# A change to a kernel

A Trainium2 kernel in raw Bass. Each change is traced through the code before it is run; then its result is given, and at the end why.

## The inputs

From the reference program:

~~~python
D_MODEL = 1024
BATCH = 1
SEQ = 256
DEPTH = 1
EPS = 1e-6
A_GROUPS = 8
A_GROUP_DIM = D_MODEL // A_GROUPS
A_WIDTH = A_GROUPS * A_GROUP_DIM
CHUNK = 128
B_HEADS = 8
B_HEAD_DIM = D_MODEL // 16
B_V_DIM = 2 * B_HEAD_DIM
QK_WIDTH = B_HEADS * 2 * B_HEAD_DIM
B_WIDTH = B_HEADS * B_V_DIM
Q_BLOCK = 128
IN_COLS = 2 * A_WIDTH + 2 * QK_WIDTH + B_WIDTH
N_GROUPS = 4
EXPERTS_PER_GROUP = 8
N_EXPERTS = N_GROUPS * EXPERTS_PER_GROUP
TOP_K = 2
D_EXPERT = D_MODEL // 4
MOE_BLOCK = 128
DEPTH_2 = 2
GRID_W = 64
CTX_LEN = 256
HEAD_DIM = 64
ATTN_W = D_MODEL // 2
N_Q_HEADS = ATTN_W // HEAD_DIM
N_KV_HEADS = N_Q_HEADS // 4
Q_PER_KV = N_Q_HEADS // N_KV_HEADS
KV_W = N_KV_HEADS * HEAD_DIM
POOL_W = D_MODEL // 4
POOL_WINDOWS = (2, 4, 8, 16)
N_POOL_GROUPS = len(POOL_WINDOWS)
POOL_GROUP_W = POOL_W // N_POOL_GROUPS
FFT_W = D_MODEL // 4
N_FFT_GROUPS = 4
FFT_GROUP_W = FFT_W // N_FFT_GROUPS
MIX_W = ATTN_W + POOL_W + FFT_W
IN_W = ATTN_W + 2 * KV_W + POOL_W + FFT_W
def setup_inputs(seed=0):
    out = dict(first_inputs(seed))
    for name, value in second_inputs(seed + 1).items():
        if name != "x":
            out[name + "_2"] = value
    return out
def setup_inputs(seed=0):
    import zlib
    import numpy as np
    out = dict(_drawn_inputs(seed))
    spreads = {}
    factors = {'v_norm_g': 14.325,
     'b_s': 8.96,
     'q_norm_g': 4.628,
     'k_norm_g': 3.259,
     'lambda_k1': 8.0,
     'lambda_q2': 8.0,
     'sub_norm_g': 12.29,
     'b_gate': 3.435,
     'b_rg': 31.397,
     'b_re': 17.588,
     'ctx_2': 4.879,
     'ada_b_2': 18.107,
     'q_gain_2': 40.918,
     'k_gain_2': 37.606,
     'pool_scale_2': 28.456,
     'norm2_g': 3.868,
     'c_ctx_2': 3.094,
     'ffn1_w_gu_2': 3.885,
     'ffn1_w_down_2': 3.96,
     'fft_w_2': 3.798,
     'ffn2_w_gu_2': 3.929,
     'ffn2_w_down_2': 3.912}
    for name, (base, spread) in spreads.items():
        noise = np.random.default_rng([zlib.crc32(name.encode()), seed]).standard_normal(out[name].shape)
        drawn = base * np.exp(spread * noise) if base else spread * noise
        out[name] = __import__('jax').numpy.asarray(drawn.astype(out[name].dtype))
    for name, factor in factors.items():
        out[name] = (out[name] * factor).astype(out[name].dtype)
    return out
~~~

## The kernel

This version passes the check below. Parts that the changes do not touch are left out, as marked.

~~~python
import math
from collections import Counter
from contextlib import ExitStack
from concourse import mybir
F32 = mybir.dt.float32
F32R = mybir.dt.float32r
ACT = mybir.ActivationFunctionType
ALU = mybir.AluOpType
AX = mybir.AxisListType.X
P = 128
D = 1024
KT = D // P
S = 256
TB = S // P
# ... lines 15 to 19 left out
LAYERS = 2
D_FF = ((8 * D // 3 + 127) // 128) * 128
FT_HALF = D_FF // P // 2
N_MOD = 9
MODT = N_MOD * KT
# ... lines 25 to 28 left out
HD = 64
# ... lines 30 to 34 left out
CHUNK = 2048
N1, N2, BG, VG, CV, PS, FG, SN, QN, KN, QG2, KG2, N_COLS = 0, 8, 16, 32, 40, 56, 60, 68, 69, 70, 71, 73, 75
IDENT, MEAN_D, MEAN_P, MEAN_HD, ROT, DUP0, DUP1, DFT_C, DFT_S, N_MATS = range(10)
# ... lines 38 to 60 left out
    def at(self, key, back=0):
        return self.n[key] - back
# ... lines 63 to 79 left out
def build(nc, a, out):
    ctx = ExitStack()
    with ctx:
# ... lines 83 to 93 left out
        XC = sb("XC", [P, KT, 2 * S])
        hH, hL = (sb(n, [P, KT, 2 * S], F32R) for n in ("hH", "hL"))
# ... lines 96 to 100 left out
        T = [sb(f"T{i}", [P, 512]) for i in range(6)]
        SQ = T[4:6]
        ACC = T[4]
        union_of = {"R0": cursor[0]}
        R = [sb(f"R{i}", [P, 512]) for i in range(2)]
        MATS = sb("MATS", [P, N_MATS, P])
        WR = sb("WR", [P, KT, N_GROUPS + N_EXPERTS])
        BR = sb("BR", [P, N_GROUPS + N_EXPERTS])
        PT = sb("PT", [P, N_COLS])
# ... lines 110 to 113 left out
        GQ = sb("GQ", [P, 2])
        ONE = sb("ONE", [P, 2])
        DESC = sb("DESC", [P, N_GROUPS + PER_GROUP])
        EPSC = sb("EPSC", [P, 1])
        SM, SM2 = sb("SM", [P, 32]), sb("SM2", [P, 32])
        SM3 = sb("SM3", [P, 16])
        union = cursor[0]
        def at(kb, name, shape, dt=F32):
            return nc.alloc_sbuf_tensor_at(name, shape, dt, offset=union + 1024 * kb)
        QK = at(0, "QK", [P, 2 * HEADS, S])
        MH, ML = at(0, "MH", [P, KT, S], F32R), at(8, "ML", [P, KT, S], F32R)
        VB = at(16, "VB", [P, TB, D])
        ZB = at(24, "ZB", [P, KT, S])
        VA = at(32, "VA", [P, TB, D])
        WST = at(40, "WST", [P, KT, P])
        BSB = at(44, "BSB", [P, KT, P])
        YAH, YAL = at(48, "YAH", [P, KT, S], F32R), at(56, "YAL", [P, KT, S], F32R)
        YBH, YBL = at(64, "YBH", [P, KT, S], F32R), at(72, "YBL", [P, KT, S], F32R)
        XS = at(48, "XS", [P, 2, TB, D])
# ... lines 133 to 139 stand in the diff
        MT = at(80, "MT", [P, MT_COLS])
        def in_raw(name, slot, offset, shape, dt=F32):
            n = 4
            for d in shape[1:]:
# ... lines 144 to 146 left out
        W2T = [in_raw(f"W2T{i}", i, 0, [P, 2, D]) for i in range(2)]
        W2T += [at(64 + 8 * i, f"W2T{2 + i}", [P, 2, D]) for i in range(2)]
# ... lines 149 to 196 left out
        HTH, HTL = hH[:, :, 0:S], hL[:, :, 0:S]
# ... lines 198 to 203 left out
        B = [ctx.enter_context(nc.psum_tensor(f"B{i}", [P, 512], F32)) for i in range(8)]
        raw_loaded = [sem(f"raw_loaded{i}") for i in range(RAW_SLOTS)]
        hi_done = [sem(f"hi_done{i}") for i in range(RAW_SLOTS)]
        lo_done = [sem(f"lo_done{i}") for i in range(RAW_SLOTS)]
        slot_used = [sem(f"slot_used{i}") for i in range(RAW_SLOTS)]
        ada_loaded = [sem(f"ada_loaded{i}") for i in range(4)]
        ada_used = [sem(f"ada_used{i}") for i in range(4)]
# ... lines 211 to 228 stand in the diff
        E = {n: sem(n) for n in names}
        dma_total = Counter()
        def mat(i):
            return MATS[:, i, :]
        def bank2(b):
            return B[b][:].rearrange("p (a n) -> p a n", a=2)
        def pair(x, j):
            return x[:, 2 * j:2 * j + 2, :].rearrange("p a n -> p (a n)")
        def attention_pairs(l):
            pairs = [(h, P * i, 0, 2 * S) for h in range(0, 8, 2) for i in range(TB)]
# ... lines 239 to 244 stand in the diff
        ADA_CHUNKS = range(8, 12)
        ADA_LATE = len(ADA_CHUNKS) + HEADS
        assert ADA_LATE + 4 + 2 == ADA_STEPS
        MIX_STEPS = 4
        def ada_beside(l, u):
            if l + 1 < LAYERS:
                last, left = len(attention_pairs(l)) + 1, ADA_STEPS - MIX_STEPS
                return {k * last // (left - 1): (l + 1) * ADA_STEPS + MIX_STEPS + k for k in range(left)}.get(u)
        def projection_order(l):
            return (0, 1, 2, 3, 4) if l + 1 < LAYERS else (0, 1, 3, 4, 2)
# ... lines 255 to 258 left out
        vectors = [(flat(a[name]).rearrange("(r p) -> r p", p=P), PA[c0:c0 + k, :])
                   for name, c0, k in (("norm1_g", N1, 8), ("norm2_g", N2, 8), ("b_gate", BG, 16), ("v_norm_g", VG, 8),
                                       ("c_2", CV, 8), ("c_ctx_2", CV + 8, 8), ("pool_scale_2", PS, 4),
                                       ("final_gain_2", FG, 8), ("sub_norm_g", SN, 1))]
        vectors += [(a[name][:, :], PA[c0:c0 + a[name].shape[0], half * HD:(half + 1) * HD])
# ... lines 264 to 269 stand in the diff
        block = ctx.enter_context(nc.Block())
        @block.sync
        def _(sp):
            t = Tally(sp)
            def chunk(first, second, words):
                s = t.take()
                if t.n[f"fill{s}"] > 1:
                    sp.wait_ge(slot_used[s], t.at(f"fill{s}", 1))
                h0 = words[0]
                sp.dma_start(RAW[s][:, 0:h0].rearrange("p (k n) -> p k n", n=first.shape[-1]), first)\
                    .then_inc(raw_loaded[s], 16)
                sp.dma_start(RAW[s][:, h0:h0 + words[1]].rearrange("p (k n) -> p k n", n=second.shape[-1]), second)\
# ... lines 282 to 285 left out
            def ffn(l, gu, down):
                g = a[gu][l].rearrange("(k p) (t h n) -> p k t h n", p=P, t=2, h=2)
                w = a[down][l].rearrange("(h k p) n -> p h k n", p=P, h=2)
                for half in range(2):
                    for j in range(FT_HALF):
                        if l == 0 and gu == "ffn1_w_gu_2" and half == 0 and j == 2:
                            sp.wait_ge(E["acc_done"], 1)
                        chunk(g[:, :, 0, half, j * P:(j + 1) * P], g[:, :, 1, half, j * P:(j + 1) * P], (1024, 1024))
                    for m, k0, ks in DOWN_CHUNKS:
                        mid, to = k0 + (ks + 1) // 2, k0 + ks
                        chunk(w[:, half, k0:mid, m * P:(m + 1) * P], w[:, half, mid:to, m * P:(m + 1) * P],
# ... lines 297 to 308 stand in the diff
                columns(w_in, 4 * D + 256 * c)
            for c in range(4):
                columns(w_in, D + 256 * c)
            for c in range(4):
# ... lines 313 to 316 left out
            def into(block, e):
                s = block % 4
                sp.dma_start(W13[s][:, 0], w1[:, e, :, :]).then_inc(w13_loaded[s], 16)
                sp.dma_start(W13[s][:, 1], w3[:, e, :, :]).then_inc(w13_loaded[s], 16)
            def out_of(block, e):
                s = block % 4
                sp.dma_start(W2T[s][:], w2[:, e, :, :]).then_inc(w2_loaded[s], 16)
            for c in range(4):
# ... lines 325 to 328 left out
                if c == 0:
                    sp.wait_ge(E["sc_read"], 2 * TB * HEADS)
                    sp.dma_start(MT[:], a["moe_tables"]).then_inc(E["tables_loaded"], 16)
                elif c == 1:
                    sp.wait_ge(E["pv_done"], HEADS)
                    sp.wait_ge(E["ya_ready"], 8)
                    into(0, 0)
                elif c == 2:
                    sp.wait_ge(E["zb_ready"], KT // 2)
# ... lines 338 to 340 left out
            sp.wait_ge(E["up_read"], 8)
            into(2, 2)
            sp.wait_ge(E["x_ready"], 4)
# ... lines 344 to 346 left out
            sp.wait_ge(ada_used[2], ADA_STEPS // 2)
            sp.wait_ge(ada_used[3], ADA_STEPS // 2)
# ... lines 349 to 351 left out
            for i in range(2, PAIRS):
                blocks = [b for b in (2 * i, 2 * i + 1) if b < BLOCKS]
                if blocks[-1] >= N_EXPERTS and len(expert) == N_EXPERTS:
                    sp.wait_ge(E["eid_ready"], 1)
                    expert += [sp.value_load(EIDI[0:1, j:j + 1], min_val=0, max_val=N_EXPERTS - 1) for j in range(EXTRA)]
                sp.wait_ge(E["main_done"], i - 1)
                for b in blocks:
                    into(b, expert[b])
                sp.wait_ge(E["y_done"], 2 * (i - 1))
                for b in blocks:
                    out_of(b, expert[b])
            sp.wait_ge(E["y_done"], 2 * (PAIRS - 1))
# ... lines 364 to 370 left out
            for j in range(4):
                half, blk = j // 2, j % 2
# ... lines 373 to 377 left out
        def _(pool):
# ... lines 379 to 382 left out
            def squares(tiles, n, fresh, c0=0):
                for k in range(tiles):
                    fresh(k)
                    x = XC[:, k, c0:c0 + n]
                    acc, sq = ACC[:, c0:c0 + n], R[1][:, c0:c0 + n]
                    ins = nc.gpsimd.tensor_tensor(acc if k == 0 else sq, x, x, ALU.mult)
                    if k > 0:
                        link(ins)
                        ins = nc.gpsimd.tensor_tensor(acc, acc, sq, ALU.add)
                    if k < tiles - 1:
                        link(ins)
                ins.then_inc(E["acc_ready"], 1)
# ... lines 395 to 405 left out
            def squares(tiles, fresh, c0):
                for k in range(tiles):
                    fresh(k)
                    ins = square_into(k, c0, S, k == 0)
                    if k < tiles - 1:
                        link(ins)
                ins.then_inc(E["acc_ready"], 1)
# ... lines 413 to 435 left out
            def ada_weights(l, i0, i1, first, wait):
                v = a["ada_w_2"][l].rearrange("(h k p) (i b n) -> p h k i b n", p=P, h=2, b=2, n=S)
                def two_steps(i, fresh, wait):
                    for k in range(2):
                        if k and wait:
                            wait()
                        for half in range(2):
                            place = 2 * k + half
                            if not fresh:
# ... lines 445 to 450 left out
                    for i in range(i0 + 1, i1):
                        two_steps(i, False, None)
            def inputs_used():
                pool.wait_ge(E["ws_done"], 2)
# ... lines 455 to 460 stand in the diff
            pool.dma_start(BSB[:].rearrange("p g t -> p (g t)"), flat(a["b_s"]).partition_broadcast(P))\
                .then_inc(E["misc_loaded"], 16)
            pool.dma_start(BR[:, 0:N_GROUPS], a["b_rg"][0].partition_broadcast(P)).then_inc(E["misc_loaded"], 16)
            pool.dma_start(BR[:, N_GROUPS:], a["b_re"][0].partition_broadcast(P)).then_inc(E["misc_loaded"], 16)
            pool.dma_start(WR[:, :, 0:N_GROUPS], a["w_rg"][0].rearrange("(k p) n -> p k n", p=P))\
                .then_inc(E["misc_loaded"], 16)
            pool.dma_start(WR[:, :, N_GROUPS:], a["w_re"][0].rearrange("(k p) n -> p k n", p=P))\
                .then_inc(E["misc_loaded"], 16)
            pool.dma_start(DESC[:], a["descending"].partition_broadcast(P)).then_inc(E["misc_loaded"], 16)
            pool.dma_start(ASEL[:], a["ada_select"]).then_inc(E["misc_loaded"], 16)
            dma_total["misc"] = 16 * 12
            pool.wait_ge(E["ws_loaded"], 16)
            nc.gpsimd.affine_select(out=WS[:], in_=WS[:], compare_op=ALU.is_ge, fill=0.0, base=0,
                                    pattern=[[0, KT], [-1, P]], channel_multiplier=1).then_inc(E["ws_masked"], 1)
            ada_weights(0, 0, ADA_LATE // 2, True, inputs_used)
            ada_weights(0, ADA_LATE // 2, ADA_STEPS // 2 - 1, False, yb_used)
            squares(KT - 1, by_pair, 0)
# ... lines 478 to 480 left out
            pool.dma_start(POOL[:], a["pool_mix"]).then_inc(E["mix_consts_loaded"], 16)
            pool.dma_start(DFT[:], a["dft"]).then_inc(E["mix_consts_loaded"], 16)
            pool.dma_start(TRIG[:], a["trig"]).then_inc(E["mix_consts_loaded"], 16)
            pool.dma_start(FW[:], a["fft_w_2"].rearrange("l (t p) n -> p l t n", p=P))\
                .then_inc(E["mix_consts_loaded"], 16)
            nc.gpsimd.memset(PWB[:], 0.0).then_inc(E["pwb_zero"], 1)
            pool.wait_ge(E["pwb_zero"], 1)
            for l in range(LAYERS):
                for g in range(4):
                    p0 = HD * (g % 2)
                    pool.dma_start(PWB[p0:p0 + HD, l, g // 2, p0:p0 + HD], a["pool_w_2"][l, g])\
                        .then_inc(E["mix_consts_loaded"], 16)
# ... lines 493 to 503 left out
        def _(ve):
            t = Tally(ve)
            V = nc.vector
            def link(ins):
                ins.then_inc(E["vec_step"], 1)
                ve.wait_ge(E["vec_step"], t.next("vec_step"))
            def got(name):
                ve.wait_ge(E[name], t.next(name))
            def products():
                s, n = t.use()
                ve.wait_ge(slot_used[s], n)
            def prep(words=CHUNK):
                s = t.take()
                ve.wait_ge(hi_done[s], t.next(f"split{s}"))
                V.tensor_tensor(LO[s][:, :words], RAW[s][:, :words], HI[t.hi[s]][:, :words].bitcast(F32),
                                ALU.subtract).then_inc(lo_done[s], 1)
            def split(hi, lo, x, done):
                link(V.tensor_copy(hi, x))
                V.tensor_tensor(lo, x, hi.bitcast(F32), ALU.subtract).then_inc(E[done], 1)
            def rstd(r):
                got("std_ready")
                link(V.reciprocal(r, r))
# ... lines 526 to 533 stand in the diff
            V.tensor_scalar(GQ[:, 0:1], PT[:, QN:QN + 1], HD ** -0.5, None, ALU.mult)
            V.tensor_scalar(GQ[:, 1:2], PT[:, SN:SN + 1], 1.0 - LAM_INIT, None, ALU.mult).then_inc(E["params_ready"], 1)
            def ada_read(n):
                l, tiles = n // ADA_STEPS, ADA_W // P
                m0 = n % ADA_STEPS * tiles
                got("ada_done")
                V.tensor_tensor(MOD[:, l, m0:m0 + tiles, :], B[7][:, 0:2 * tiles].rearrange("p (m v) -> p m v", v=2),
                                bc(ADB[:, l, m0:m0 + tiles], 2, [P, tiles, 2]), ALU.add).then_inc(E["mod_read"], 1)
            def ada_end(l):
                ada_read((l + 1) * ADA_STEPS - 1)
                ve.wait_ge(E["mod_read"], ADA_STEPS * (l + 1))
                for k in (1, 4, 7):
                    m = MOD[:, l, k * KT:(k + 1) * KT, :]
                    ins = V.tensor_scalar(m, m, 1.0, None, ALU.add)
                for k in (2, 8):
# ... lines 549 to 566 stand in the diff
                if 1 <= c <= 8:
                    r = R[(c - 1) % 2][:]
                    rstd(r)
                    gain = GQ[:, 0:1] if c - 1 < 4 else PT[:, KN:KN + 1]
                    V.scalar_tensor_tensor(pair(QK, c - 1), pair(QK, c - 1), gain, r, ALU.mult, ALU.mult)\
                        .then_inc(E["qk_ready"], 1)
                if c in ADA_CHUNKS[1:]:
                    ada_read(c - ADA_CHUNKS[1])
            ve.wait_ge(E["misc_loaded"], dma_total["misc"])
# ... lines 576 to 579 left out
            got("lam_exps")
            link(V.tensor_tensor(SM[:, 4:5], SM[:, 3:4], SM[:, 2:3], ALU.subtract))
# ... lines 582 to 584 left out
            for h in range(HEADS):
                sc = SC[h % 2]
                got("scores_done")
                for i in range(TB):
# ... lines 589 to 595 left out
                    ve.wait_ge(E["sc_read"], t.at("sc_read"))
# ... lines 597 to 600 left out
                ve.wait_ge(E["exp_ready"], t.next("exp_ready", TB))
# ... lines 602 to 611 left out
                if h < 4:
# ... lines 613 to 622 left out
                    else:
                        link(ins)
                        link(V.tensor_scalar(SM[:, 8:24], SM[:, 8:24], 1.0 / P, EPS, ALU.mult, ALU.add))
                        V.tensor_copy(R[0][:, 0:16], SM[:, 8:24]).then_inc(E["var_ready"], 1)
# ... lines 627 to 645 left out
                    V.tensor_tensor(T[2][:], B[4 + h % 2][:], pair(ZB, j), ALU.mult).then_inc(E["ya_ready"], 1)
# ... lines 647 to 729 left out
            def low(i):
                blk, half = i // 2, i % 2
                got("tok_ready")
                v = "p (j k) -> p k j"
                dst = slice(P * blk + HD * half, P * blk + HD * (half + 1))
# ... lines 735 to 921 left out
            def mixers(l):
# ... lines 923 to 930 left out
                for i in range(6):
# ... lines 932 to 944 left out
                    if i < 5:
                        w = n if i < 4 else 2 * S
                        rstd(R[i % 2][:, :w])
                        gain = PT[:, QG2 + l:QG2 + l + 1] if i < 4 else PT[:, KG2 + l:KG2 + l + 1]
# ... lines 949 to 1024 left out
        def _(act):
            t = Tally(act)
            A = nc.scalar
            def got(name):
                act.wait_ge(E[name], t.next(name))
# ... lines 1030 to 1038 left out
                return s
            def prep(words=CHUNK):
                s = take()
                A.activation(HI[t.hi[s]][:, :words], RAW[s][:, :words], ACT.Copy).then_inc(hi_done[s], 1)
# ... lines 1043 to 1089 stand in the diff
                if c == 0:
                    other_inputs()
                products()
                if c < 8:
                    A.activation(pair(QK, c), B[4 + c % 2][:], ACT.Copy)
                    A.activation(SQ[c % 2][:], B[4 + c % 2][:], ACT.Square).then_inc(E["sq_ready"], 1)
                else:
                    A.activation(VB[:, :, 256 * (c - 8):256 * (c - 7)], bank2(4 + c % 2), ACT.Copy)\
                        .then_inc(E["vb_ready"], 1)
                if 1 <= c <= 8:
                    if c >= 3:
                        act.wait_ge(E["qk_ready"], c - 2)
                    root(B[2 + (c - 1) % 2][:], R[(c - 1) % 2][:])
# ... lines 1103 to 1105 left out
            A.activation(SM[:, 2:4], SM[:, 0:2], ACT.Exp).then_inc(E["lam_exps"], 1)
            def head_probs(h):
                got("probT_done")
                A.activation(T[3][:, 0:3 * P], B[2][:, 0:3 * P], ACT.Copy).then_inc(E["probT_ready"], 1)
            def head_out(h):
                got("pv_done")
                A.activation(QK[:, h, :], B[3][:, 0:S], ACT.Copy).then_inc(E["o_ready"], 1)
            for h in range(HEADS):
                if h >= 1:
                    head_probs(h - 1)
                for i in range(TB):
                    got("max_ready")
                    for c in range(2):
                        col = 8 * (h % 2) + 4 * i + c
                        ins = A.activation(SC[h % 2][i][:, c, :], SC[h % 2][i][:, c, :], ACT.Exp,
                                           bias=SM3[:, col + 2:col + 3], accum_out=SM2[:, col:col + 1])
                    ins.then_inc(E["exp_ready"], 1)
# ... lines 1123 to 1126 left out
                if h < 4:
                    products()
                    A.activation(VA[:, :, 256 * h:256 * (h + 1)], bank2(4 + h % 2), ACT.Copy).then_inc(E["va_copied"], 1)
                else:
                    t.use()
                if h == 3:
                    got("var_ready")
                    A.activation(R[0][:, 0:16], R[0][:, 0:16], ACT.Sqrt).then_inc(E["std_ready"], 1)
            head_probs(HEADS - 1)
            head_out(HEADS - 1)
            act.wait_ge(E["mod_read"], ADA_LATE)
            act.wait_ge(E["o_ready"], HEADS)
            for j in range(4):
                A.activation(SQ[j % 2][:], pair(QK, j), ACT.Square).then_inc(E["sq_ready"], 1)
                if j >= 1:
                    if j >= 3:
                        act.wait_ge(E["yb_ready"], j - 2)
# ... lines 1144 to 1146 left out
            act.wait_ge(E["yb_ready"], 2)
# ... lines 1148 to 1179 left out
            for i in range(4):
                blk, half = i // 2, i % 2
# ... lines 1182 to 1259 left out
            def mixers(l):
                n = 2 * S if l + 1 < LAYERS else S
                sets = n // S
                for c in projection_order(l):
# ... lines 1264 to 1269 left out
                    elif c == 2:
                        A.activation(QQ[:, 4, :], B[4][:], ACT.Copy).then_inc(E["q_copied"], 1)
                        for kv in range(2):
                            src = B[5][:].rearrange("p (b n) -> p b n", b=4)[:, :, kv * HD:(kv + 1) * HD]
# ... lines 1274 to 1280 left out
                for i in range(6):
# ... lines 1282 to 1289 left out
                    if 1 <= i <= 2:
                        p = i - 1
                        for s in range(sets):
                            got("pool_done")
                            for g in range(2):
                                rows = slice(HD * g, HD * (g + 1))
# ... lines 1296 to 1320 left out
                for u in range(len(pairs) + 2):
                    if u < len(pairs):
                        h, q0, k0, nk = pairs[u]
                        got("max_ready")
                        for c in range(2):
                            i = (2 * u + c) % 4
                            A.activation(PROBS[i][:, :nk], B[SCORE_BANKS[(2 * u + c) % 3]][:, :nk], ACT.Exp,
                                         bias=SM[:, 12 + i:13 + i], scale=HD ** -0.5, accum_out=SM2[:, i:i + 1])\
# ... lines 1329 to 1333 left out
                    if 1 <= u <= len(pairs):
                        h, q0, k0, nk = pairs[u - 1]
                        got("probT_done")
                        for c in range(2):
                            A.activation(T[2 + c][:, :nk], B[2 + c][:, :nk], ACT.Copy).then_inc(E["probT_ready"], 1)
# ... lines 1339 to 1357 left out
            for j in range(4):
                got("fin_done")
                half, b = j // 2, j % 2
                A.activation(OUTB[:, b, 512 * half:512 * (half + 1)], B[1 + j][:], ACT.Copy).then_inc(E["outb_ready"], 1)
        @block.tensor
        def _(pe):
            t = Tally(pe)
            mm = nc.tensor.matmul
            release = {}
            def got(name):
                pe.wait_ge(E[name], t.next(name))
            def claim(b, reader, count=None):
                if b in release:
                    name, n = release[b]
                    pe.wait_ge(E[name], n)
                release[b] = (reader, count or t.next(reader))
# ... lines 1374 to 1379 left out
            def exact(o, wh, wl, xh, xl, first=True, last=True, **more):
                mm(o, wh, xh, start=first, stop=False, **more)
                mm(o, wh, xl, start=False, stop=False, **more)
                return mm(o, wl, xh, start=False, stop=last, **more)
# ... lines 1384 to 1394 left out
            def tokens(s, block, o, col=0, w=256):
                wh, wl = slot(s, k=KT)
                rows = slice(P * block, P * (block + 1))
                for k in range(KT):
# ... lines 1399 to 1412 stand in the diff
                mm(B[0][:, :n], mat(MEAN_D), ACC[:, :n], start=True, stop=False)
                got("sq_ready")
                mm(B[0][:, :n], mat(MEAN_D), SQ[1][:, :n], start=False, stop=True).then_inc(E["stats_done"], 1)
            def mean_of_half(v, b, acc, sq):
                claim(b, "std_ready")
# ... lines 1418 to 1420 left out
                mm(o, mat(MEAN_D), ACC[:, v * S:(v + 1) * S], start=True, stop=False)
                for i in range(KT - EVEN):
                    got("sq_ready")
                    ins = mm(o, mat(MEAN_D), sq[:, i * S:(i + 1) * S], start=False, stop=(i == KT - EVEN - 1))
                ins.then_inc(E["stats_done"], 1)
            def half_tile(b, v, wh, wl, xh, xl, fresh=None, beside=None):
                cols, last = slice(v * S, (v + 1) * S), len(wh) - 1
                for k in range(last + 1):
                    if fresh:
                        fresh(k)
# ... lines 1431 to 1433 left out
                return ins
            def stats(m, i, b, n=512):
                claim(b, "std_ready")
                got("sq_ready")
# ... lines 1438 to 1470 stand in the diff
                for m in range(ADA_W // P):
                    ins = mm(B[7][:, 2 * m:2 * m + 2], adt(n)[:, m * P:(m + 1) * P], ASEL[:],
                             start=True, stop=True)
                ins.then_inc(E["ada_done"], 1)
            def ada(n):
                if n % ADA_STEPS and n != ADA_LATE:
                    ada_finish(n - 1)
                claim(6, "ada_copied", n + 1)
                for half in range(2):
                    place = 2 * (n % 2) + half
                    pe.wait_ge(ada_loaded[place], 32 * (n // 2 + 1))
                    for j in range(COL_TILES):
                        ins = mm(bank2(6)[CT_W * j:CT_W * (j + 1)], CS[:, COL_TILES * half + j, :],
                                 ADW[n // ADA_STEPS][place][:, j],
                                 start=(half == 0), stop=(half == 1))
                    ins.then_inc(ada_used[place], 1)
            for c in range(12):
# ... lines 1488 to 1494 stand in the diff
                    claim(b, "vb_ready")
# ... lines 1496 to 1501 stand in the diff
                    pe.wait_ge(E["cs_ready"], 2)
                    pe.wait_ge(E["misc_loaded"], dma_total["misc"])
                if c in ADA_CHUNKS:
                    ada(c - ADA_CHUNKS[0])
            pe.wait_ge(E["qk_ready"], 8)
            pe.wait_ge(E["vb_ready"], 4)
            def head_probs(h):
                claim(2, "probT_ready", h + 1)
                got("prob_ready")
                sc = SC[h % 2]
                nc.tensor.transpose(B[2][:, 0:P], sc[0][:, 0, :], mat(IDENT))
                got("prob_ready")
                nc.tensor.transpose(B[2][:, P:2 * P], sc[1][:, 0, 0:P], mat(IDENT))
                nc.tensor.transpose(B[2][:, 2 * P:3 * P], sc[1][:, 0, P:S], mat(IDENT)).then_inc(E["probT_done"], 1)
            def head_out(h):
# ... lines 1517 to 1522 left out
                mm(B[3][:, P:S], v[:, 1, :], pT[:, 2 * P:3 * P], start=False, stop=True).then_inc(E["pv_done"], 1)
            for h in range(HEADS):
                for i in range(TB):
                    nk = P * (i + 1)
                    for c in range(2):
                        rows = slice(HD * c, HD * (c + 1))
# ... lines 1529 to 1532 left out
                ins.then_inc(E["scores_done"], 1)
# ... lines 1534 to 1549 left out
                if h == 3:
                    got("va_ready")
                    t.next("std_ready")
                    pe.wait_ge(E["wst_ready"], 2)
                    for g in range(KT):
# ... lines 1555 to 1559 left out
                        if g % 2:
                            ins.then_inc(E["z_done"], 1)
# ... lines 1562 to 1699 left out
            def into_ffn(order, stat):
# ... lines 1701 to 1704 left out
                for i, v in enumerate(order):
                    for j in range(2):
# ... lines 1707 to 1709 left out
                        for which in range(2):
# ... lines 1711 to 1715 left out
                            fresh = None
                            if b == 0:
                                def fresh(k, i=i):
                                    pe.wait_ge(E["h_ready"], base + KT * i + k + 1)
# ... lines 1720 to 1762 left out
            def mixers(l):
# ... lines 1764 to 1768 left out
                for v in range(sets):
                    for c in range(2):
# ... lines 1771 to 1773 left out
                        for m in range(2):
# ... lines 1775 to 1779 left out
                            fresh = None
                            if b == 0:
                                def fresh(k, v=v):
                                    pe.wait_ge(E["h_ready"], base + KT * v + k + 1)
# ... lines 1784 to 1867 left out
                for u in range(len(pairs) + 2):
                    if u < len(pairs):
# ... lines 1870 to 1873 left out
                        for c, b in enumerate(banks):
                            rows = slice(HD * c, HD * (c + 1))
# ... lines 1876 to 1944 left out
            for j in range(4):
                side, blk = j // 2, j % 2
# ... lines 1947 to 1956 left out
def constants():
    import numpy as np
    i = np.arange(P)
    mats = np.zeros((P, N_MATS, P))
# ... lines 1961 to 2024 left out
    got = run_bass_kernel_spmd(nc, [given], core_ids=[0])
    return got.results[0]["out"]
~~~

## The check

Each version is built for the chip and then run in the instruction-level simulator with its race detector on. The run must end, and the outputs must be finite and agree with the reference within bounds. A version can fail by a data race, a semaphore race, a deadlock, NaN or inf, wrong values, a read of memory that it has not written, or a refusal by the build. The simulator fills memory that was never written with NaN and refuses most reads of bytes that still belong to an earlier tile.

## Change 1, to the kernel above

~~~diff
--- before.py
+++ after.py
@@ -133,7 +133,7 @@
         WS = at(64, "WS", [P, KT, P])
         PA = at(68, "PA", [N_COLS, P])
         PB = at(69, "PB", [MODT, LAYERS, P])
-        HF1 = at(72, "HF1", [P, KT, S])
+        XN = at(72, "XN", [P, TB, D])
         ND = at(80, "ND", [P, TB, S])
         LV = at(82, "LV", [P, 4, HD])
         W13 = [at(kb, f"W13_{i}", [P, 2, KT, S]) for i, kb in enumerate((16, 32, 48, 0))]
@@ -211,18 +211,18 @@
         w13_loaded = [sem(f"w13_loaded{i}") for i in range(4)]
         w2_loaded = [sem(f"w2_loaded{i}") for i in range(4)]
         names = (
-            "x_loaded ctx_loaded rows_loaded ws_loaded mats_loaded misc_loaded mix_consts_loaded "
+            "xa_loaded xb_loaded gain_loaded ident_loaded ctx_loaded rows_loaded ws_loaded mats_loaded misc_loaded mix_consts_loaded "
             "tables_loaded out_stored "
-            "params_done x_done ws_done sq_used stats_done z_done scores_done probT_done pv_done "
+            "gain_done params_done xn_done x_done ws_done stats_done z_done scores_done probT_done pv_done "
             "logits_done tok_done rank_done base_done rows_done first_done second_done main_done turn_done y_done "
             "gate_done acc_done part_done rot_done dup_done pool_done "
             "pwb_done fftab_done fft_done yf_done fin_done ada_done "
-            "vec_step params_ready mod_read var_ready r_ready h_ready qk_ready vb_ready va_ready zb_ready ya_ready yb_ready "
+            "vec_step gain_ready xr_ready params_ready mod_read var_ready r_ready h_ready qk_ready vb_ready va_ready zb_ready ya_ready yb_ready "
             "lam_sums sc_read max_ready prob_ready up_read merged_ready logits_read top_ready m2_ready "
             "h2_ready assign_ready low_ready extra_ready slot_ready eid_ready diag_ready sel_ready selt_ready "
             "mid_ready second_ready turned_ready ylow_ready "
             "gated hid_ready x_ready xn_ready qn_ready q_ready mix_ready hf_done "
-            "ada_copied cs_ready x_copied wst_ready sq_ready std_ready va_copied lam_exps exp_ready probT_ready "
+            "xs_ready ada_copied cs_ready x_copied wst_ready sq_ready std_ready va_copied lam_exps exp_ready probT_ready "
             "o_ready gate_ready exp4_ready exp2_ready tok_ready rows_ready first_ready sil_ready yhigh_ready silu_ready hf_ready q_copied kd_ready v_ready pf_ready pm_ready "
             "ab_ready ft_ready mix_hi outb_ready "
             "pool_step ws_masked pwb_zero acc_ready").split()
@@ -239,6 +239,7 @@
             if l + 1 < LAYERS:
                 pairs += [(h, S + P * i, S, S) for h in range(0, 8, 2) for i in range(TB)]
             return pairs
+        X_BANKS = (6, 7, 1)
         MIX_BANKS = (0, 5)
         TOK_BANKS, ROW_BANKS = (3, 4, 5, 0), (1, 6)
         SCORE_BANKS, PROBS = (0, 1, 5), (T[0], T[1], T[4], T[5])
@@ -264,6 +265,7 @@
                     for name, c0 in (("q_norm_g", QN), ("k_norm_g", KN), ("q_gain_2", QG2), ("k_gain_2", KG2))
                     for half in range(2)]
         vectors.append((a["ada_b_2"].rearrange("l (r p) -> r l p", p=P), PB[:]))
+        gain, vectors = vectors[0], vectors[1:]
         dma_total["rows"] = 16 * len(vectors)
         def bc(x, dim, shape):
             return x.unsqueeze(dim).to_broadcast(shape)
@@ -297,12 +299,15 @@
                               ((mid - k0) * P, (to - mid) * P))
             x_v = a["x"][0].rearrange("(b p) d -> p b d", p=P)
             c_v = a["ctx_2"][0].rearrange("(b p) d -> p b d", p=P)
-            sp.dma_start(XS[:, 0], x_v).then_inc(E["x_loaded"], 16)
+            sp.dma_start(XS[:, 0, 0, :], x_v[:, 0, :]).then_inc(E["xa_loaded"], 16)
+            sp.dma_start(XS[:, 0, 1, :], x_v[:, 1, :]).then_inc(E["xb_loaded"], 16)
             w_in = a["w_in"][0]
             for c in range(8):
                 columns(w_in, 2 * D + 256 * c)
                 if c == 0:
-                    sp.wait_ge(E["rows_loaded"], dma_total["rows"])
+                    for row, dst in vectors:
+                        sp.dma_start(dst, row).then_inc(E["rows_loaded"], 16)
+                elif c == 1:
                     sp.dma_start(XS[:, 1], c_v).then_inc(E["ctx_loaded"], 16)
                     sp.dma_start(WS[:], a["w_s"][0].rearrange("g t s -> t g s")).then_inc(E["ws_loaded"], 16)
             for c in range(4):
@@ -455,6 +460,7 @@
                 pool.wait_ge(E["h_ready"], KT)
             def yb_used():
                 pool.wait_ge(E["merged_ready"], 4)
+            pool.wait_ge(E["xb_loaded"], 16)
             for i, name in enumerate(("lambda_q1", "lambda_k1", "lambda_q2", "lambda_k2")):
                 pool.dma_start(LV[:, i, :], a[name][0].partition_broadcast(P)).then_inc(E["misc_loaded"], 16)
             pool.dma_start(ND[:], a["neg_dist"]).then_inc(E["misc_loaded"], 16)
@@ -526,8 +532,24 @@
             V.memset(EPSC[:], EPS)
             V.memset(CS[:], 0.0).then_inc(E["silu_ready"], START["silu_ready"])
             V.memset(ONE[:], 1.0).then_inc(E["gated"], START["gated"])
+            got("gain_done")
+            V.tensor_copy(PT[:, N1:N1 + KT], B[7][:, 0:KT]).then_inc(E["gain_ready"], 1)
+            xr, xss = SM2[:, 0:TB], SM2[:, TB:2 * TB]
+            ve.wait_ge(E["xb_loaded"], 16)
+            V.scalar_tensor_tensor(XN[:, 1, :], XS[:, 0, 1, :], 1.0, XS[:, 0, 1, :], ALU.mult, ALU.mult,
+                                   accum_out=xss[:, 1:2]).then_inc(E["xs_ready"], 1)
+            ve.wait_ge(E["xs_ready"], 3)
+            V.reciprocal(xr, xss).then_inc(E["xr_ready"], 1)
+            ve.wait_ge(E["xr_ready"], 1)
+            V.tensor_scalar(XN[:, 1, :], XS[:, 0, 1, :], xr[:, 1:2], None, ALU.mult).then_inc(E["xr_ready"], 1)
+            prep()
+            ve.wait_ge(E["gain_ready"], 1)
+            for k in range(KT):
+                got("hf_ready")
+                V.scalar_tensor_tensor(hL[:, k, 0:S], bank2(k // 2)[:, k % 2, :], PT[:, N1 + k:N1 + k + 1],
+                                       hH[:, k, 0:S].bitcast(F32), ALU.mult, ALU.subtract).then_inc(E["h_ready"], 1)
             got("params_done")
-            V.tensor_copy(PT[:], B[0][:, 0:N_COLS])
+            V.tensor_copy(PT[:, KT:], B[0][:, KT:N_COLS])
             for l in range(LAYERS):
                 ins = V.tensor_copy(ADB[:, l, :], B[0][:, P + l * P:P + l * P + MODT])
             link(ins)
@@ -549,18 +571,6 @@
                     m = MOD[:, l, k * KT:(k + 1) * KT, :]
                     ins = V.tensor_scalar(m, m, 0.5, None, ALU.mult)
                 link(ins)
-            prep()
-            def norm_first(hf, gain):
-                rstd(R[0][:, :S])
-                for k in range(KT + 2):
-                    if k < KT:
-                        V.scalar_tensor_tensor(hf[:, k, :], XC[:, k, 0:S], PT[:, gain + k:gain + k + 1], R[0][:, :S],
-                                               ALU.mult, ALU.mult).then_inc(E["xn_ready"], 1)
-                    if k >= 2:
-                        got("hf_ready")
-                        V.tensor_tensor(hL[:, k - 2, 0:S], hf[:, k - 2, :], hH[:, k - 2, 0:S].bitcast(F32), ALU.subtract)\
-                            .then_inc(E["h_ready"], 1)
-            norm_first(HF1, N1)
             for c in range(12):
                 prep()
                 t.use()
@@ -1043,47 +1053,45 @@
             def root(mean, r):
                 got("stats_done")
                 A.activation(r, mean, ACT.Sqrt, bias=EPSC[:]).then_inc(E["std_ready"], 1)
-            def squares(fresh):
-                for k in range(KT):
-                    fresh(k)
-                    if k >= 2:
-                        got("sq_used")
-                    A.activation(SQ[k % 2][:, :S], XC[:, k, :S], ACT.Square).then_inc(E["sq_ready"], 1)
-            def first_high(hf):
-                for k in range(KT):
-                    got("xn_ready")
-                    A.activation(hH[:, k, 0:S], hf[:, k, :], ACT.Copy).then_inc(E["hf_ready"], 1)
             def last_square(n, residuals):
                 t.n["x_ready"] += residuals
                 act.wait_ge(E["x_ready"], t.n["x_ready"])
                 A.activation(SQ[1][:, :n], XC[:, KT - 1, :n], ACT.Square).then_inc(E["sq_ready"], 1)
                 root(B[0][:, :n], R[0][:, :n])
-            act.dma_start(MATS[:], a["mats"]).then_inc(E["mats_loaded"], 16)
-            for src, dst in vectors:
-                act.dma_start(dst, src).then_inc(E["rows_loaded"], 16)
-            def to_features(v):
-                for c in range(4):
-                    got("x_done")
-                    A.activation(XC[:, 2 * c:2 * c + 2, v * S:(v + 1) * S], bank2((4 * v + c + 1) % 8), ACT.Copy)\
-                        .then_inc(E["x_copied"], 1)
-            def from_start(k):
-                act.wait_ge(E["x_copied"], 4)
-            to_features(0)
+            act.dma_start(MATS[:, IDENT, :], a["mats"][:, IDENT, :]).then_inc(E["ident_loaded"], 16)
+            act.dma_start(gain[1], gain[0]).then_inc(E["gain_loaded"], 16)
+            act.dma_start(MATS[:, IDENT + 1:, :], a["mats"][:, IDENT + 1:, :]).then_inc(E["mats_loaded"], 16)
+            def to_features():
+                for v in (1, 0):
+                    for c in range(4):
+                        got("x_done")
+                        A.activation(XC[:, 2 * c:2 * c + 2, v * S:(v + 1) * S], bank2(X_BANKS[c % 3]), ACT.Copy)\
+                            .then_inc(E["x_copied"], 1)
+            act.wait_ge(E["xa_loaded"], 16)
+            A.activation(XN[:, 0, :], XS[:, 0, 0, :], ACT.Square, accum_out=SM2[:, TB:TB + 1]).then_inc(E["xs_ready"], 1)
+            act.wait_ge(E["xs_ready"], 2)
+            A.activation(SM2[:, TB:2 * TB], SM2[:, TB:2 * TB], ACT.Sqrt, bias=EPSC[:], scale=1.0 / D)\
+                .then_inc(E["xs_ready"], 1)
+            act.wait_ge(E["xr_ready"], 1)
+            A.activation(XN[:, 0, :], XS[:, 0, 0, :], ACT.Copy, scale=SM2[:, 0:1]).then_inc(E["xr_ready"], 1)
             prep()
-            squares(from_start)
-            root(B[0][:, :S], R[0][:, :S])
-            first_high(HF1)
+            act.wait_ge(E["gain_ready"], 1)
+            for k in range(KT):
+                if k % 2 == 0:
+                    got("xn_done")
+                A.activation(hH[:, k, 0:S], bank2(k // 2)[:, k % 2, :], ACT.Copy, scale=PT[:, N1 + k:N1 + k + 1])\
+                    .then_inc(E["hf_ready"], 1)
             def ada_copy(n):
                 act.wait_ge(ada_used[2 * (n % 2) + 1], n // 2 + 1)
                 A.activation(adt(n)[:], B[6][:], ACT.Copy).then_inc(E["ada_copied"], 1)
             def other_inputs():
-                to_features(1)
+                to_features()
                 got("params_ready")
                 for v in range(2):
                     A.activation(CS[:, :, v], PT[:, CV + v * KT:CV + (v + 1) * KT], ACT.Silu).then_inc(E["cs_ready"], 1)
                 for i in range(2):
                     got("ws_done")
-                    A.activation(WST[:, 4 * i:4 * i + 4, :].rearrange("p g t -> p (g t)"), B[1 + i][:], ACT.Copy)\
+                    A.activation(WST[:, 4 * i:4 * i + 4, :].rearrange("p g t -> p (g t)"), B[i][:], ACT.Copy)\
                         .then_inc(E["wst_ready"], 1)
             for c in range(12):
                 prep()
@@ -1399,14 +1407,6 @@
                     ins = exact(o, hH[:, k, rows], hL[:, k, rows], wh[:, k, col:col + w], wl[:, k, col:col + w],
                                 k == 0, k == KT - 1)
                 return ins
-            def mean_of_squares():
-                claim(0, "std_ready")
-                for k in range(KT):
-                    got("sq_ready")
-                    ins = mm(B[0][:, :S], mat(MEAN_D), SQ[k % 2][:, :S], start=(k == 0), stop=(k == KT - 1))
-                    if k < KT - 2:
-                        ins.then_inc(E["sq_used"], 1)
-                return ins
             def mean_of_sums(n):
                 claim(0, "std_ready")
                 got("acc_ready")
@@ -1438,33 +1438,42 @@
                 mm(B[b][:, :n], mat(m), SQ[i % 2][:, :n], start=True, stop=True).then_inc(E["stats_done"], 1)
             def wait_h(k):
                 got("h_ready")
-            pe.wait_ge(E["mats_loaded"], 16)
-            def to_features(v):
-                for c in range(4):
-                    b = (4 * v + c + 1) % 8
-                    claim(b, "x_copied")
-                    for m in range(2):
-                        for blk in range(TB):
-                            ins = nc.tensor.transpose(bank2(b)[:, m, blk * P:(blk + 1) * P],
-                                                      XS[:, v, blk, (2 * c + m) * P:(2 * c + m + 1) * P], mat(IDENT))
-                    ins.then_inc(E["x_done"], 1)
-            pe.wait_ge(E["x_loaded"], 16)
-            to_features(0)
-            pe.wait_ge(E["rows_loaded"], dma_total["rows"])
-            claim(0, "params_ready")
-            nc.tensor.transpose(B[0][:, 0:N_COLS], PA[:], mat(IDENT)[0:N_COLS, 0:N_COLS])
-            for l in range(LAYERS):
-                ins = nc.tensor.transpose(B[0][:, P + l * P:P + l * P + MODT], PB[:, l, :], mat(IDENT)[0:MODT, 0:MODT])
-            ins.then_inc(E["params_done"], 1)
-            mean_of_squares().then_inc(E["stats_done"], 1)
-            pe.wait_ge(E["ctx_loaded"], 16)
-            to_features(1)
-            pe.wait_ge(E["ws_masked"], 1)
-            for i in range(2):
-                claim(1 + i, "wst_ready")
-                for g in range(4):
-                    ins = nc.tensor.transpose(B[1 + i][:, g * P:(g + 1) * P], WS[:, 4 * i + g, :], mat(IDENT))
-                ins.then_inc(E["ws_done"], 1)
+            pe.wait_ge(E["ident_loaded"], 16)
+            pe.wait_ge(E["gain_loaded"], 16)
+            claim(7, "gain_ready")
+            nc.tensor.transpose(B[7][:, 0:KT], PA[N1:N1 + KT, :], mat(IDENT)[N1:N1 + KT, N1:N1 + KT])\
+                .then_inc(E["gain_done"], 1)
+            pe.wait_ge(E["xr_ready"], 3)
+            for c in range(4):
+                claim(c, "h_ready", 2 * (c + 1))
+                for m in range(2):
+                    for blk in range(TB):
+                        ins = nc.tensor.transpose(bank2(c)[:, m, blk * P:(blk + 1) * P],
+                                                  XN[:, blk, (2 * c + m) * P:(2 * c + m + 1) * P], mat(IDENT))
+                ins.then_inc(E["xn_done"], 1)
+            def other_inputs():
+                pe.wait_ge(E["rows_loaded"], dma_total["rows"])
+                claim(0, "params_ready")
+                nc.tensor.transpose(B[0][:, 0:N_COLS], PA[:], mat(IDENT)[0:N_COLS, 0:N_COLS])
+                for l in range(LAYERS):
+                    ins = nc.tensor.transpose(B[0][:, P + l * P:P + l * P + MODT], PB[:, l, :], mat(IDENT)[0:MODT, 0:MODT])
+                ins.then_inc(E["params_done"], 1)
+                pe.wait_ge(E["ctx_loaded"], 16)
+                for v in (1, 0):
+                    for c in range(4):
+                        b = X_BANKS[c % 3]
+                        claim(b, "x_copied")
+                        for m in range(2):
+                            for blk in range(TB):
+                                ins = nc.tensor.transpose(bank2(b)[:, m, blk * P:(blk + 1) * P],
+                                                          XS[:, v, blk, (2 * c + m) * P:(2 * c + m + 1) * P], mat(IDENT))
+                        ins.then_inc(E["x_done"], 1)
+                pe.wait_ge(E["ws_masked"], 1)
+                for i in range(2):
+                    claim(i, "wst_ready")
+                    for g in range(4):
+                        ins = nc.tensor.transpose(B[i][:, g * P:(g + 1) * P], WS[:, 4 * i + g, :], mat(IDENT))
+                    ins.then_inc(E["ws_done"], 1)
             def ada_finish(n):
                 got("ada_copied")
                 claim(7, "mod_read")
@@ -1488,7 +1497,7 @@
                 s = chunk()
                 b = 4 + c % 2
                 if c < 8:
-                    claim(b, "sq_ready", KT + c + 1)
+                    claim(b, "sq_ready", c + 1)
                     for m in range(2):
                         ins = features(s, m * P, bank2(b)[:, m, :], hH, hL, S, wait_h if c == 0 and m == 0 else None)
                 else:
@@ -1496,6 +1505,9 @@
                     for blk in range(TB):
                         ins = tokens(s, blk, bank2(b)[:, blk, :])
                 used(ins, s)
+                if c == 0:
+                    other_inputs()
+                    pe.wait_ge(E["mats_loaded"], 16)
                 if 1 <= c <= 8:
                     stats(MEAN_HD, c - 1, 2 + (c - 1) % 2)
                 if c == ADA_CHUNKS[0]:
~~~

### Trace

1. The diff, in order.
- `HF1` (72 KiB, `[P, KT, S]`) becomes `XN` (72 KiB, `[P, TB, D]`).
- New semaphores: `xa_loaded`, `xb_loaded`, `gain_loaded`, `ident_loaded`, `gain_done`, `xn_done`, `gain_ready`, `xr_ready`, `xs_ready`. `x_loaded` and `sq_used` go.
- `X_BANKS = (6, 7, 1)`; `gain` is split off `vectors`.
- sync: x in two DMAs; rows issued at c == 0, ctx and `WS` at c == 1.
- pool: a wait on `xb_loaded`.
- vector: gain copy, sum of squares, reciprocal, scaling, low halves into `hL`; `PT[:, KT:]` later; `norm_first` goes.
- scalar: split `MATS` load, square, root, scaling, high halves into `hH`; `to_features` moves into `other_inputs`; `WST` from banks 0 and 1.
- tensor: gain transpose in bank 7, `XN` transposes in banks 0 to 3, other inputs after chunk 0; `claim(b, "sq_ready", c + 1)`.

2. Space. `XN` is 2 * 1024 * 4 = 8192 bytes, and `HF1` was 8 * 256 * 4 = 8192 bytes. Both cover 72 to 80 KiB. `XS` ends at 64, `WS` at 68, `PA` and `PB` by 70, and `ND` starts at 80. No overlap arises.

3. Gain and rows. `vectors[0]` is `norm1_g` into `PA[0:8, :]`. `dma_total["rows"]` is formed after the slice, so it counts exactly what sync issues. The gain transpose reads `PA[0:8, :]` and the 8 by 8 corner of the identity after `ident_loaded` and `gain_loaded`, giving `[128, 8]` in bank 7. The vector engine copies it to `PT[:, 0:8]`, and both readers wait for `gain_ready` at 1. The later `PT[:, KT:]` copy fills columns 8 to 74 from the same columns of bank 0. Every column is written once.

4. Can the shared counts of `xs_ready` be met by the wrong increment? The scalar Square adds one, the vector sum adds one. The scalar root waits for 2, which needs both, and then adds the third. The vector reciprocal waits for 3. No other increment exists, so each wait has one meaning. `EPSC` is set earlier on the vector queue than the sum whose increment the root needs. The skill page on PSUM calls that queue strict FIFO, and an attached increment fires on completion.

5. `xr_ready`: reciprocal makes 1; the two scalings wait for 1 and raise it to 3; tensor waits for 3. The vector wait at 1 can only first be met by the reciprocal, since the scalar increment itself waits for 1. `xss` is `SM2[:, 2:4]` and `xr` is `SM2[:, 0:2]`, so the reciprocal does not overwrite its input. The value is 1 / sqrt(ss / 1024 + EPS), as required.

6. The `XN` halves. Each is first scratch for its squares, then rewritten by the same engine after waits that cover its first write. x half 0 is read after `xa_loaded`, half 1 after `xb_loaded`. Tensor reads both halves only after `xr_ready` 3. The later `XS[:, 0]` transposes inherit both loads through that wait, and `XS[:, 1]` waits on `ctx_loaded`.

7. Banks 0 to 3. For c = 0, `claim(0, "h_ready", 2)` records the release, and four transposes fill 512 columns and add `xn_done` 1. Scalar takes k = 0 and 1 from bank 0, vector takes k after `hf_ready`. A middle trip, c = 2, has k = 4 and 5 and release at 6; the last, c = 3, releases at 8. Vector reads after scalar for each k, so `h_ready` 2(c + 1) covers both readers.

8. Could two engines touch one bank at once? After the scalar read of k = 0 it goes straight to k = 1, also in bank 0, while vector reads k = 0 there. Both are reads. The Trainium skill's PSUM page says simultaneous scalar and vector reads of one bank and quadrant raise `PSUM_COLLISION` on silicon. Nothing orders this pair for even k. Bytes are not in conflict: columns 0:256 against 256:512, and neither is written. Whether the simulator reports read against read is not stated, so this stays an open risk, the largest here.

9. Counters of the removed blocks. Eight `sq_ready` increments, eight tensor waits on them, and the offset KT in the claim go together: chunk c's release is now c + 1. One `stats_done`, one scalar root, one `rstd` and one tensor claim on `std_ready` go together, so the first `std_ready` belongs to bank 2 on all three engines. Eight `xn_ready` increments and waits go together. `hf_ready` and `h_ready` keep eight each, so `wait_h` and the pool's `h_ready` KT still match.

10. The other inputs. Tensor order after chunk 0: rows, params in bank 0 (released by `h_ready` 2), then v = 1, 0 with banks 6, 7, 1, 6, 6, 7, 1, 6. Scalar uses `X_BANKS[c % 3]` in the same order. Repeat claims wait for the preceding `x_copied` of that bank; bank 7's first waits for `gain_ready`, bank 1's for `h_ready` 4. `WS` then goes to bank 0 after `params_ready` and bank 1 after `x_copied` 7. Scalar reads `B[i]` for i = 0, 1, matching. Banks 6 and 7 are released to the ada work by `x_copied`.

11. Is there a cycle? Tensor chunk 0 needs the first preps and h only. Vector waits on `params_done` before its next prep; tensor gives it after chunk 0 and the rows, which sync issues after its first `columns`. Scalar's next prep precedes its `other_inputs`, and it waits for `x_done`, then `params_ready`. Vector's parameters do not depend on scalar's feature copies. Pool waits only for `xb_loaded`, then reaches the mask tensor needs. Slot reuse is in left-out lines, but chunk 0 is released before the inputs are awaited. No cycle appears.

12. `MATS` beyond the identity: tensor waits `mats_loaded` at c == 0, before the first `stats`. The identity alone serves all earlier transposes. `XN` is overwritten later by pool loads, which wait for `h_ready` KT and `ws_done` 2; both lie after the last transposes of `XN`, `PA`, `PB` and `WS`.

13. Operands. `ACT.Copy` with a `[P, 1]` scale is the affine the ScalarE page of the Trainium skill gives. The low half has one PSUM tensor input, `bank2`, and one SBUF input, which the PSUM page permits. Writes to `hH` and `hL` are full 4-byte. The low part is x * gain minus the rounded high part from the same product, so the split is sound.

14. Weighing. No missing producer, count or cycle was found. The riskiest new access is the paired scalar and vector reading of banks 0 to 3; data order is closed by `got("hf_ready")` and the `h_ready` claim, while read-read collision remains the one possible failure. The forecast is a pass, with a bank conflict as the alternative.

Verdict before the run: it passes the check (chance of passing: 68 in 100).

### Result

The version failed with a data race.

~~~text
PsumBankConflict: PSUM bank conflict (core 0): DVE READ(B0) and the earlier Activation READ(B0) both use PSUM bank 0, partitions 0-31, and nothing orders them: the earlier instruction is Activation instruction #9 and engine DVE is only synchronized with Activation instructions through #8.
Prior Instruction I-4629 : ACT Activation out=[dt.float32r@hH_50_set+512:[[4096, 128], [1, 256]]] in=[dt.float32@B0_set+256:[[512, 128], [1, 256]], 0, dt.float32@PT_73_set+1:[[75, 128], [1, 1]], 0] func=ActivationFunctionType.Copy  update:S[hf_ready]++1
Current Instruction I-1590 : DVE TensorScalarPtr wait:S[hf_ready]>=1 out=[dt.float32r@hL_51_set:[[4096, 128], [1, 256]]] in=[dt.float32@B0_set:[[512, 128], [1, 256]], dt.float32@PT_73_set:[[75, 128], [1, 1]], dt.float32@hH_50_set:[[4096, 128], [1, 256]]] op0=AluOpType.mult reverse0=False op1=AluOpType.subtract reverse1=False apply_transpose=False is_tensor_scalar_addr=False is_scalar_tensor_tensor=True is_tensor_tensor_scan=False negate_second_output=False  update:S[h_ready]++1
~~~

## Trying a fix

Step 8 names this fault. DVE's read of B0 columns 0:256 waits for `hf_ready` 1, while Activation's read of columns 256:512 raises `hf_ready` to 2. For each even `k`, the vector read must wait for the bank's second scalar read.

~~~diff
--- before.py
+++ after.py
@@ -546,5 +546,6 @@
             ve.wait_ge(E["gain_ready"], 1)
             for k in range(KT):
-                got("hf_ready")
+                if k % 2 == 0:
+                    ve.wait_ge(E["hf_ready"], t.next("hf_ready", 2))
                 V.scalar_tensor_tensor(hL[:, k, 0:S], bank2(k // 2)[:, k % 2, :], PT[:, N1 + k:N1 + k + 1],
                                        hH[:, k, 0:S].bitcast(F32), ALU.mult, ALU.subtract).then_inc(E["h_ready"], 1)
~~~

The vector waits become 2, 4, 6 and 8, so both scalar reads of a bank precede both vector reads. The tally still advances by eight. Scalar needs only `xn_done` for each further bank, and tensor fills all four without waiting for vector, so no cycle arises. `h_ready` still releases each bank. The main risk is a second fault behind this early one, in the reordered inputs or a left-out count; none is evident in the printed lines. Chance of passing: 82 in 100.

The patched version passed the check.

The run confirms that ordering both scalar reads of a bank before the vector reads of it clears the conflict, and that no second fault stood behind it in this check; the patched version was not run on a chip. The patch cures the fault. It gives up vector's even tile beside scalar's odd one of the same bank. A scalar wait on `h_ready` before each odd tile would be another place to mend.

## Why change 1 failed

The rule comes from the PSUM page of the Trainium skill, and the check enforces it: two engines may not use one bank and quadrant at once, reads against reads included, disjoint columns too. The removed `norm_first` and `first_high` kept both engines on SBUF operands, so no bank was shared there. A chip would be harmed where the reads overlap: the page measured `PSUM_COLLISION` on 20 of 20 executes for scalar-read with vector-read, with mostly wrong data. This kernel on a chip: not run.

The trace in hindsight. Step 8 found the exact pair and cited the rule, and then left it an open risk because "Whether the simulator reports read against read is not stated". The check lists a data race as a failure, and the cited page counts such reads as collisions. So step 8's "Bytes are not in conflict" has no weight. Step 14 rightly said that `got("hf_ready")` and the `h_ready` claim close the data order, but they do not keep the two readers of a bank apart, so its forecast of a pass was the false step. The first orders scalar's tile k before vector's tile k, not scalar's tile k + 1 against it; the claim holds back only tensor's later write. The patched version widens the first wait to both tiles of the bank and leaves the claim as it was.

Step 2's "No overlap arises" is false by address: `YBL` and `W2T[3]` also lie at 72 to 80 KiB, as they did over `HF1`, so only order in time keeps them apart from `XN`. Step 11's "Pool waits only for `xb_loaded`" is false too: pool also waits for `ws_loaded` before the mask, which sync supplies at c == 1. Step 12's "both lie after the last transposes" is false of `h_ready` KT for `PA`, `PB` and `WS`: the transposes it speaks of follow chunk 0, which itself waits for all of `h_ready`, and only `ws_done` 2 covers them. The message blames none of the three.

To carry over. When a change lets two engines access one PSUM bank, list for each bank and 32-partition quadrant every pair of accesses by different engines, reads against reads and disjoint columns included, and find the wait that orders each pair; a wait on tile k does not order tile k + 1 in the same bank.
